# A change to a kernel

A Trainium2 kernel in Tile for eight cores. Each change is traced through the code before it is run; then its result is given, and at the end why.

## The inputs

From the reference program:

~~~python
D_MODEL = 1024
BATCH = 1
SEQ = 256
DEPTH = 2
GRID_W = 64
CTX_LEN = 256
EPS = 1e-6
ROPE_THETA = 10000.0
Q_BLOCK = 128
N_MOD = 6
CHUNK = 128
A_GROUPS = 4
A_WIDTH = 512
A_HEAD = A_WIDTH // A_GROUPS
B_WIDTH = 512
POOL_WINDOWS = (2, 4, 8, 16)
B_GROUP = B_WIDTH // len(POOL_WINDOWS)
AB_IN = 2 * A_WIDTH + B_WIDTH
AB_OUT = A_WIDTH + B_WIDTH
HEAD_DIM = 64
C_HEADS = 8
C_KV_HEADS = 2
C_Q = C_HEADS * HEAD_DIM
C_KV = C_KV_HEADS * HEAD_DIM
D_HEADS = 8
D_NOPE = 64
D_ROPE = 32
D_V = 64
Q_RANK = 384
KV_RANK = 256
OFF_KC = C_Q
OFF_VC = OFF_KC + C_KV
OFF_CQ = OFF_VC + C_KV
OFF_CKV = OFF_CQ + Q_RANK
OFF_KR = OFF_CKV + KV_RANK
CD_IN = OFF_KR + D_ROPE
CD_OUT = C_HEADS * HEAD_DIM + D_HEADS * D_V
D_FF = 2816
N_EXPERTS = 8
TOP_K = 2
D_FF_EXPERT = 2816
kernel_name = "hybrid_diffusion_prefix_trunk"
_drawn_inputs = setup_float32
def setup_float32(seed: int = 0) -> dict:
    key = jax.random.key(0)
    ks = iter(jax.random.split(key, 32))
    n_even = (DEPTH + 1) // 2
    n_odd = DEPTH // 2
    D = D_MODEL
    def nrm(shape, scale):
        return scale * jax.random.normal(next(ks), shape, jnp.float32)
    def gain(shape):
        return 1.0 + 0.1 * jax.random.normal(next(ks), shape, jnp.float32)
    return {
        "x": nrm((BATCH, SEQ, D), 1.0),
        "c": nrm((BATCH, D), 1.0),
        "ctx": nrm((BATCH, CTX_LEN, D), 1.0),
        "c_ctx": nrm((D,), 1.0),
        "ada_w": nrm((DEPTH, D, N_MOD * D), D ** -0.5),
        "ada_b": nrm((DEPTH, N_MOD * D), 0.02),
        "ab_w_in": nrm((n_even, D, AB_IN), D ** -0.5),
        "a_v_gain": gain((n_even, A_WIDTH)),
        "a_w_s": nrm((n_even, A_GROUPS, CHUNK, CHUNK), CHUNK ** -0.5),
        "a_b_s": gain((n_even, A_GROUPS, CHUNK)),
        "b_w_pool": nrm((n_even, len(POOL_WINDOWS), B_GROUP, B_GROUP), B_GROUP ** -0.5),
        "b_scale": gain((n_even, B_WIDTH)),
        "ab_w_out": nrm((n_even, AB_OUT, D), AB_OUT ** -0.5),
        "ffn_w_gate": nrm((n_even, D, D_FF), D ** -0.5),
        "ffn_w_up": nrm((n_even, D, D_FF), D ** -0.5),
        "ffn_w_down": nrm((n_even, D_FF, D), D_FF ** -0.5),
        "cd_w_in": nrm((n_odd, D, CD_IN), D ** -0.5),
        "c_q_gain": gain((n_odd, HEAD_DIM)),
        "c_k_gain": gain((n_odd, HEAD_DIM)),
        "d_cq_gain": gain((n_odd, Q_RANK)),
        "d_ckv_gain": gain((n_odd, KV_RANK)),
        "d_w_uq": nrm((n_odd, Q_RANK, D_HEADS * (D_NOPE + D_ROPE)), Q_RANK ** -0.5),
        "d_w_ukv": nrm((n_odd, KV_RANK, D_HEADS * (D_NOPE + D_V)), KV_RANK ** -0.5),
        "cd_w_out": nrm((n_odd, CD_OUT, D), CD_OUT ** -0.5),
        "moe_router": nrm((n_odd, D, N_EXPERTS), D ** -0.5),
        "moe_w_gate": nrm((n_odd, N_EXPERTS, D, D_FF_EXPERT), D ** -0.5),
        "moe_w_up": nrm((n_odd, N_EXPERTS, D, D_FF_EXPERT), D ** -0.5),
        "moe_w_down": nrm((n_odd, N_EXPERTS, D_FF_EXPERT, D), D_FF_EXPERT ** -0.5),
        "final_gain": gain((D,)),
    }
def setup_float32(seed=0):
    import zlib
    import numpy as np
    out = dict(_drawn_inputs(seed))
    spreads = {}
    factors = {'c_q_gain': 8.0, 'c_k_gain': 7.016, 'd_cq_gain': 3.794}
    for name, (base, spread) in spreads.items():
        noise = np.random.default_rng([zlib.crc32(name.encode()), seed]).standard_normal(out[name].shape)
        drawn = base * np.exp(spread * noise) if base else spread * noise
        out[name] = __import__('jax').numpy.asarray(drawn.astype(out[name].dtype))
    for name, factor in factors.items():
        out[name] = (out[name] * factor).astype(out[name].dtype)
    return out
def setup_inputs():
    return {k: jnp.asarray(v).astype(jnp.bfloat16) for k, v in setup_float32(0).items()}
~~~

## The kernel

This version passes the check below. Parts that the changes do not touch are left out, as marked.

~~~python
import numpy as np
import concourse.bass as bass
# ... lines 3 to 8 stand in the diff
AX = mybir.AxisListType
G = [list(range(8))]
A8 = ("core_a", "core_b", "hbm")
EPS = 1e-6
NE = 8
FS = 352
MT = [(0, 128), (128, 128), (256, 96)]
def input_shard_spec():
    return {
        "ada_w": (None, None, A8),
        "ada_b": (None, A8),
        "a_w_s": (None, None, ("core_b", "hbm"), None),
        "a_b_s": (None, None, ("core_b", "hbm")),
        "ffn_w_gate": (None, None, A8),
        "ffn_w_up": (None, None, A8),
        "ffn_w_down": (None, A8, None),
        "moe_w_gate": (None, None, None, A8),
        "moe_w_up": (None, None, None, A8),
        "moe_w_down": (None, None, A8, None),
    }
def _pool_table():
    t = np.zeros((8, 96, 4, 64), np.float32)
    for r in range(8):
        s = 32 * r - 8
        for g, w in enumerate((2, 4, 8, 16)):
            for i in range(32):
# ... lines 35 to 57 left out
        out[r, :32, 128:160] = np.concatenate([cd[sl], cd[sl]], 1)
        out[r, :32, 160:192] = np.concatenate([-sd[sl], sd[sl]], 1)
        out[r, 32:, 0:64] = 1.0
        out[r, 32:, 128:160] = 1.0
    return out
def kernel(tc, ins, outs):
    nc = tc.nc
    V, S, T, P = nc.vector, nc.scalar, nc.tensor, nc.gpsimd
    c_pool = nc.inline_tensor(_pool_table(), name="c_pool")
    c_rope = nc.inline_tensor(_rope_table(), name="c_rope")
    tri = np.triu(np.ones((128, 128), np.float32), 1)
    c_mat = nc.inline_tensor(np.concatenate([np.eye(128, dtype=np.float32), tri], 1), name="c_mat")
    es = []
    def sbpool(name, **kw):
        p = tc.sbuf_pool(name=name, bufs=1, **kw)
        es.append(p)
        return p.__enter__()
    wp = sbpool("wts")
    pers = sbpool("pers")
    cur = [pers]
    def phase(name):
        if cur[0] is not pers:
            es.pop().__exit__(None, None, None)
        cur[0] = sbpool(name, reuse_waits="tile") if name else pers
    psp = tc.psum_pool(name="ps", bufs=8)
# ... lines 83 to 89 stand in the diff
        p, n = dst.shape[0], int(np.prod(dst.shape[1:]))
        nrs[0] += 1
        x, y, t = (at([p, n], F32, f"rsq{a}{nrs[0]}") for a in "xyt")
        V.tensor_scalar_add(x[:], src, EPS)
        V.tensor_single_scalar(y[:].bitcast(I32), x[:].bitcast(I32), 1, OP.logical_shift_right)
        V.tensor_scalar(y[:].bitcast(I32), y[:].bitcast(I32), -1.0, float(0x5F3759DF), OP.mult, OP.add)
        for i in range(2):
            V.scalar_tensor_tensor(t[:], y[:], -0.5, y[:], OP.mult, OP.mult)
            V.tensor_mul(t[:], t[:], x[:])
            V.scalar_tensor_tensor(dst if i else y[:], t[:], 1.5, y[:], OP.add, OP.mult)
    def wt(shape, off, name):
        return wp.tile(shape, BF, name=name, tag=name, offset=off)
    def at(shape, dt, name, **kw):
        return (pers if name in PERS else cur[0]).tile(shape, dt, name=name, tag=name, **kw)
# ... lines 104 to 109 stand in the diff
    ch = nc.s_assert_within(128 * (pid // 4), 0, 128)
    own = nc.s_assert_within(32 * pid, 0, 224)
    vrow = at([49, 128], BF, "vrow")
    def vload(a, b, src):
        ld(out=vrow[a:b, :], in_=src.rearrange("(k p) -> k p", p=128))
    vload(0, 8, ins["c"][0, :])
    vload(8, 16, ins["c_ctx"][:])
    cm32 = at([128, 256], F32, "cm32")
    ld(out=cm32[:], in_=c_mat[:])
    tx = at([128, 1024], BF, "tx")
    tcx = at([128, 1024], BF, "tcx")
    th = at([96, 1024], BF, "th")
    ld(out=tx[:], in_=xd[0, bass.ds(ch, 128), :])
    ld(out=tcx[:], in_=cd_[0, bass.ds(ch, 128), :])
    for v, src in enumerate((xd, cd_)):
        ld(out=th[48 * v:48 * v + 8, :], in_=src[0, bass.ds(pre, 8), :])
        ld(out=th[48 * v + 8:48 * v + 40, :], in_=src[0, bass.ds(own, 32), :])
        ld(out=th[48 * v + 40:48 * v + 48, :], in_=src[0, bass.ds(post, 8), :])
    GU = 11328
    DN = 6144
    w_ada0 = wt([128, 8, 768], 40960, "w_ada0")
    w_in = [wt([128, 8, 512], 8192 * i, f"w_in{i}") for i in range(3)]
    w_out = wt([128, 8, 1024], 24576, "w_out")
    w_fg = wt([128, 8, FS], 5 * GU, "w_fg")
    w_fu = wt([128, 8, FS], 5 * GU + 5632, "w_fu")
    w_fd = wt([128, 3, 1024], 6 * GU, "w_fd")
    w_ada1 = wt([128, 8, 768], 6 * GU + DN, "w_ada1")
    w_cd = wt([128, 8, 1440], 8 * GU, "w_cd")
    w_co = wt([128, 8, 1024], 8 * GU + 23040, "w_co")
    w_uq = wt([128, 3, 768], 8 * GU + 39424, "w_uq")
    w_ukv = wt([128, 2, 1024], 8 * GU + 44032, "w_ukv")
    def kp(src):
# ... lines 142 to 148 stand in the diff
    vload(32, 36, ins["b_scale"][0, :])
    vload(36, 44, ins["final_gain"][:])
    vload(44, 47, ins["d_cq_gain"][0, :])
    vload(47, 49, ins["d_ckv_gain"][0, :])
# ... lines 153 to 159 stand in the diff
    ld(out=bsb[:], in_=ins["a_b_s"][0:1].flatten().partition_broadcast(128).rearrange("a (g p) -> a g p", g=4))
    wpl = at([128, 4, 128], BF, "wpl")
    ld(out=wpl[:], in_=ins["b_w_pool"][0].rearrange("g i o -> i g o"))
    ptf = at([96, 4, 64], F32, "ptf")
# ... lines 164 to 177 stand in the diff
    for i, nm in enumerate(("c_q_gain", "c_k_gain")):
        g = ins[nm][0:1, :].flatten().partition_broadcast(64)
        ld(out=gqk[:, 2 * i, :], in_=g)
        ld(out=gqk[:, 2 * i + 1, 0:32], in_=g[:, 32:64])
        ld(out=gqk[:, 2 * i + 1, 32:64], in_=g[:, 0:32])
# ... lines 183 to 202 stand in the diff
    V.memset(onesD[:], 1.0 / 1024)
    ones1 = at([128, 128], BF, "ones1")
    V.memset(ones1[:], 1.0)
    vt_ps = bank(BF)
    T.transpose(vt_ps[:, 0:16], vrow[0:16, :], ident[0:16, 0:16])
    ct = at([128, 16], F32, "ct")
    V.tensor_copy(ct[:], vt_ps[:, 0:16])
    cth = at([128, 16], F32, "cth")
    S.activation(cth[:], ct[:], ACT.Tanh, scale=0.5)
    V.tensor_scalar(cth[:], cth[:], 0.5, 0.5, OP.mult, OP.add)
    V.tensor_mul(ct[:], ct[:], cth[:])
    sil = at([128, 8, 4], BF, "sil")
    ctv = ct[:].rearrange("p (v k) -> p k v", v=2)
    V.tensor_copy(sil[:, :, 0:2], ctv)
    silf = at([128, 8, 2], F32, "silf")
    V.tensor_copy(silf[:], sil[:, :, 0:2])
    V.tensor_sub(sil[:, :, 2:4], ctv, silf[:])
    vr_ps = bank(BF)
    T.transpose(vr_ps[:, 0:49], vrow[0:49, :], ident[0:49, 0:49])
    vec = at([128, 49], F32, "vec")
    V.tensor_copy(vec[:], vr_ps[:, 0:49])
    vgain, bscale, fgain = vec[:, 28:32], vec[:, 32:36], vec[:, 36:44]
    cqg, ckvg = vec[:, 44:47], vec[:, 47:49]
    def ada_mods(l, w):
        ps = bank()
        pv = ps[:, 0:24].rearrange("p (i v) -> p i v", v=4)
        for i in range(6):
            for k in range(8):
                T.matmul(pv[:, i, :], w[:, k, 128 * i:128 * i + 128], sil[:, k, :], start=(k == 0), stop=(k == 7), skip_group_check=True)
        m = at([128, 6, 2], F32, f"mine{l}")
        t = at([128, 6, 2], F32, f"mt{l}")
        vb = vec[:, 16 + 6 * l:22 + 6 * l].unsqueeze(2).to_broadcast([128, 6, 2])
        V.tensor_add(t[:], pv[:, :, 2:4], vb)
        V.tensor_add(m[:], pv[:, :, 0:2], t[:])
        every = at([128, 8, 12], F32, f"mods{l}")
        gather(every[:], m[:].rearrange("p i v -> p (i v)"), "R p f -> S p R f")
        M = every[:].rearrange("p r (i v) -> p (r i) v", v=2)
        sc1 = at([128, 8, 2], F32, f"sc1_{l}")
        sc2 = at([128, 8, 2], F32, f"sc2_{l}")
        V.tensor_scalar_add(sc1[:], M[:, 8:16, :], 1.0)
        V.tensor_scalar_add(sc2[:], M[:, 32:40, :], 1.0)
        return dict(sh1=M[:, 0:8, :], sc1=sc1, g1=M[:, 16:24, :], sh2=M[:, 24:32, :], sc2=sc2, g2=M[:, 40:48, :])
    def xchg(out, in_, **kw):
        with tc.collective(replica_groups=G, shared_outs=[out], sems=1) as cc:
            (recv,) = cc.sems
            inc = cc.remote_dma_broadcast_einops(out, in_, remote_sem=recv, **kw)
            cc.wait_inc(recv, inc, acquire=[out])
    def gather(out, in_, pat, **kw):
        xchg(out, in_, repeat=pat, **kw)
    def a2a(out, in_, pat="R p S f -> S p R f"):
# ... lines 253 to 259 stand in the diff
    rst = at([128, 4], F32, "rst")
    rsq(rst[:], ms[:])
    xT = at([128, 8, 64], F32, "xT")
    pst = bank(BF)
    pv = pst[:].rearrange("p (k t) -> p k t", k=8)
# ... lines 265 to 288 stand in the diff
        for v in range(2):
# ... lines 290 to 296 stand in the diff
            T.matmul(ps[:], hC[:, k, v, :], w_in[1][:, k, :], start=(k == 0), stop=(k == 7))
        vf = at([128, 512], F32, f"vf{v}")
        S.activation(vf[:], ps[:], ACT.Gelu)
        S.activation(junk[:, 0:512], vf[:], ACT.Square, scale=512 ** -0.5, accum_out=ms2[:, v:v + 1])
        V.tensor_copy(vg[v][:], vf[:])
    rs2 = at([128, 2], F32, "rs2")
    rsq(rs2[:], ms2[:])
# ... lines 304 to 310 stand in the diff
    for g in range(4):
        for k in range(8):
# ... lines 313 to 319 stand in the diff
    psv = pss[:, 0:256].rearrange("p (g v t) -> p g v t", g=4, v=2)
    for g in range(4):
# ... lines 322 to 328 stand in the diff
    psp_ = bank()
# ... lines 330 to 336 stand in the diff
    for g in range(4):
        T.matmul(pyv[:, g, :], wpl[:, g, :], pool_t[:, g, :], start=True, stop=True, skip_group_check=True)
    V.tensor_mul(cat[:, 4:8, :], pyv, bscale.unsqueeze(2).to_broadcast([128, 4, 64]))
    tmp = at([128, 8, 64], F32, "tmp")
    def vb(a):
        return a.unsqueeze(3).to_broadcast([128, 8, 2, 32])
    def v4(a):
        return a.rearrange("p k (v t) -> p k v t", v=2)
    def resid(ps, g, n=64):
        pv = ps[:, 0:8 * n].rearrange("p (k t) -> p k t", k=8)
        if n == 64:
            V.tensor_mul(v4(tmp[:]), v4(pv), vb(g))
        else:
            V.tensor_mul(tmp[:, :, 0:32], pv, g[:, :, 0:1].to_broadcast([128, 8, 32]))
        V.tensor_add(xT[:, :, 0:n], xT[:, :, 0:n], tmp[:, :, 0:n])
    psm = bank()
    pm = psm[:].rearrange("p (k t) -> p k t", k=8)
    for j in range(8):
# ... lines 355 to 361 stand in the diff
        S.activation(sq[:, :, 0:n], xT[:, :, 0:n], ACT.Square)
        ps = bank()
        for k in range(8):
            T.matmul(ps[:, 0:n], onesD[:], sq[:, k, 0:n], start=(k == 0), stop=(k == 7))
        rsq(rb[:, 0:n], ps[:, 0:n])
        V.tensor_mul(hN[:, :, 0:n], xT[:, :, 0:n], rb[:, 0:n].unsqueeze(1).to_broadcast([128, 8, n]))
    def modul(out, sc, sh, n=64):
        if n == 64:
            V.tensor_mul(v4(hN[:]), v4(hN[:]), vb(sc[:]))
            V.tensor_add(v4(out[:]), v4(hN[:]), vb(sh))
        else:
# ... lines 373 to 386 stand in the diff
        for w, ps in ((w_fg, pg), (w_fu, pu_)):
            for k in range(8):
# ... lines 389 to 395 stand in the diff
            T.matmul(ps[:], w_fd[0:n, m, 128 * j:128 * j + 128], fact[0:n, m, :], start=(m == 0), stop=(m == 2))
        src = ps[:].rearrange("p (s t) -> p s t", s=8)
        if j % 2:
# ... lines 399 to 410 stand in the diff
    for h0, hn, gi in ((0, 8, 0), (8, 2, 2)):
# ... lines 412 to 418 stand in the diff
    for a, b in ((0, 512), (512, 1024), (1024, 1440)):
        ps = bank()
        for k in range(8):
            T.matmul(ps[0:64, 0:b - a], h1[:, k, :], w_cd[:, k, a:b], start=(k == 0), stop=(k == 7))
# ... lines 423 to 445 stand in the diff
    V.tensor_mul(sqr[:, :, 32:64], zqk[:, :, 0:32], tabs[:, 1, :, 32:64])
    V.tensor_mul(zqk, zqk, tabs[:, 0])
    V.tensor_add(pk[:, :, 0:64], zqk[:, 0:8], sqr[:, 0:8])
    V.tensor_add(pk[:, :, 64:128].rearrange("p (a b) d -> p a b d", a=2), zqk[:, 8:10].unsqueeze(2).to_broadcast([64, 2, 4, 64]),
                 sqr[:, 8:10].unsqueeze(2).to_broadcast([64, 2, 4, 64]))
    P.tensor_copy(pk[:, :, 128:192].rearrange("p (a b) d -> p a b d", a=2),
                  zs[:, 640:768].rearrange("p (a d) -> p a d", a=2).unsqueeze(2).to_broadcast([64, 2, 4, 64]))
    krr = at([64, 2, 32], F32, "krr")
    kr = zs[:, 1408:1440]
    V.tensor_mul(krr[:, 0, 0:16], kr[:, 16:32], rtb[:, 160:176])
    V.tensor_mul(krr[:, 0, 16:32], kr[:, 0:16], rtb[:, 176:192])
    V.tensor_mul(krr[:, 1, :], kr, rtb[:, 128:160])
    V.tensor_add(pk[:, :, 352:384], krr[:, 0:1, :].to_broadcast([64, 8, 32]), krr[:, 1:2, :].to_broadcast([64, 8, 32]))
    qd = at([64, 8, 96], F32, "qd")
    qdf = qd[:].rearrange("p h d -> p (h d)")
    for a, b in ((0, 384), (384, 768)):
        ps = bank()
        for k in range(3):
            T.matmul(ps[0:64, 0:384], cnT[:, k, :], w_uq[:, k, a:b], start=(k == 0), stop=(k == 2))
        S.copy(out=qdf[:, a:b], in_=ps[0:64, 0:384])
    P.tensor_copy(pk[:, :, 192:256], qd[:, :, 0:64])
    qr = at([64, 8, 32], F32, "qr")
    def rt(a, b):
        return rtb[:, a:b].unsqueeze(1).to_broadcast([64, 8, b - a])
    V.tensor_mul(qr[:, :, 0:16], qd[:, :, 80:96], rt(160, 176))
    V.tensor_mul(qr[:, :, 16:32], qd[:, :, 64:80], rt(176, 192))
    V.tensor_mul(qd[:, :, 64:96], qd[:, :, 64:96], rt(128, 160))
    V.tensor_add(pk[:, :, 256:288], qd[:, :, 64:96], qr[:])
    for a in range(2):
        ps = bank()
        for k in range(2):
            T.matmul(ps[0:64, :], cnT[:, 3 + k, :], w_ukv[:, k, 512 * a:512 * a + 512], start=(k == 0), stop=(k == 1))
# ... lines 478 to 498 stand in the diff
    for i, d in enumerate((64, 96)):
        sc = d ** -0.5
        for b in range(2):
            c = 2 * i + b
            ps = bank()
# ... lines 504 to 518 stand in the diff
                V.tensor_copy(prT[:], ptv[0:64])
            vo = 128 if i == 0 else 384
# ... lines 521 to 527 stand in the diff
    for j in range(8):
        for r in range(8):
            T.matmul(pm[:, j, :], w_co[:, r, 128 * j:128 * j + 128], ro[:, r, :], start=(r == 0), stop=(r == 7), skip_group_check=True)
    resid(psm, m1["g1"], 32)
    norm(32)
    modul(None, m1["sc2"], m1["sh2"], 32)
    rtf = at([128, 8, 8], F32, "rtf")
    V.tensor_copy(rtf[:], rtr[:])
# ... lines 536 to 547 stand in the diff
    top = at([32, 8], F32, "top")
    V.max(top[:], lg[:])
    nv0 = at([32, 2], F32, "nv0")
    V.tensor_scalar_mul(nv0[:, 0:1], top[:, 0:1], -1.0)
    ex = at([32, 8], F32, "ex")
    S.activation(ex[:], lg[:], ACT.Exp, bias=nv0[:, 0:1])
    S.activation(nv0[:, 1:2], top[:, 1:2], ACT.Exp, bias=nv0[:, 0:1])
    V.tensor_scalar_add(nv0[:, 1:2], nv0[:, 1:2], 1.0)
    V.reciprocal(nv0[:, 1:2], nv0[:, 1:2])
    V.scalar_tensor_tensor(lg[:], lg[:], top[:, 1:2], ex[:], OP.is_ge, OP.mult)
    V.tensor_scalar_mul(hm[:, 1024:1040].bitcast(F32), lg[:], nv0[:, 1:2])
    for e in range(NE):
        P.memset(w_dn[e][96:128, 2, :], 0.0)
        ld_down(w_dn[e], ins["moe_w_down"][0, e])
    phase("ph_moe")
    iota1 = at([128, 256], BF, "iota1")
# ... lines 564 to 570 stand in the diff
        bk = [mp.tile([128, 512], F32, name=f"bk{i}", tag=f"bk{i}") for i in range(8)]
        def half(i):
            return bk[i][:].rearrange("p (a n) -> p a n", a=2)
        for i in range(8):
            V.memset(bk[i][:], 0.0)
        gt = at([128, 2, 8], F32, "gt")
        V.tensor_copy(gt[:], hall[:, :, 1024:1040].bitcast(F32))
        mk = at([128, 2, 8], BF, "mk")
        V.tensor_scalar(mk[:], gt[:], 0.0, None, OP.is_gt)
        mkf = at([128, 2, 8], F32, "mkf")
        V.tensor_copy(mkf[:], mk[:])
        rkp = bk[7][:, 0:24].rearrange("p (a e) -> p a e", a=3)
        T.matmul(rkp[:, 0, :], triu[:], mk[:, 0, :], start=True, stop=True, skip_group_check=True)
        T.matmul(rkp[:, 1, :], ones1[:], mk[:, 0, :], start=True, stop=False, skip_group_check=True)
        T.matmul(rkp[:, 1, :], triu[:], mk[:, 1, :], start=False, stop=True, skip_group_check=True)
        T.matmul(rkp[:, 2, :], ones1[:], mk[:, 0, :], start=True, stop=False, skip_group_check=True)
        T.matmul(rkp[:, 2, :], ones1[:], mk[:, 1, :], start=False, stop=True, skip_group_check=True)
        r1 = at([128, 2, 8], F32, "r1")
        V.scalar_tensor_tensor(r1[:], rkp[:, 0:2, :], 1.0, mkf[:], OP.add, OP.mult)
        cnt = at([128, 8], F32, "cnt")
        V.tensor_copy(cnt[:], rkp[:, 2, :])
        cum = at([128, 9], F32, "cum")
        V.memset(cum[:, 0:1], 0.0)
        one8 = at([128, 8], F32, "one8")
        V.memset(one8[:], 1.0)
        V.tensor_tensor_scan(cum[:, 1:9], one8[:], cnt[:], 0.0, OP.mult, OP.add)
# ... lines 597 to 604 stand in the diff
        for e in range(NE):
            for b in range(2):
                V.tensor_scalar(pe_t[e][:, b, :], iota1[:], r1[:, b, e:e + 1], None, OP.is_equal)
        cp = at([128, 2, 8], F32, "cp")
        V.tensor_add(cp[:], r1[:], cum[:, 0:8].unsqueeze(1).to_broadcast([128, 2, 8]))
        V.tensor_mul(cp[:], cp[:], mkf[:])
        chi = at([128, 2, 4], F32, "chi")
        V.tensor_reduce(chi[:, :, 0:1], cp[:], AX.X, OP.max)
        V.tensor_reduce(chi[:, :, 1:2], cp[:], AX.X, OP.add)
        V.tensor_sub(chi[:, :, 1:2], chi[:, :, 1:2], chi[:, :, 0:1])
        V.tensor_tensor(cp[:], cp[:], chi[:, :, 0:1].to_broadcast([128, 2, 8]), OP.is_equal)
        V.tensor_mul(cp[:], cp[:], gt[:])
# ... lines 617 to 623 stand in the diff
            for e in range(NE):
                if nm == "pe":
                    eng.move_shape([eng.shape_register(e)], [[(1, ns[e])]])
                else:
                    eng.move_shape([eng.shape_register(e)], [[(1, ns[e])]])
                    eng.move_shape([eng.shape_register(8 + e)], [[(1, ns[e]), (256, 2)]])
            regs[nm] = [eng.shape_register(i) for i in range(16)]
        ost = [eng.value_load(ri[0:1, 8 + e:9 + e], min_val=0, max_val=512) for eng in (V, S) for e in range(NE)]
        hg = [at([128, 8, 256], BF, f"hg{i}") for i in range(2)]
        fa = at([128, NE, 3, 256], BF, "fa")
        def do_gather(e):
            for j in range(4):
                pb = half(j)
                for a in range(2):
                    k = 2 * j + a
                    for b in range(2):
                        T.matmul(pb[:, a, :].shape_from_register(regs["pe"][e]), hall[:, b, 128 * k:128 * k + 128],
                                 pe_t[e][:, b, :].shape_from_register(regs["pe"][e]), start=(b == 0), stop=(b == 1), skip_group_check=True)
                dst = hg[e % 2][:, 2 * j:2 * j + 2, :]
                if j % 2:
                    S.activation(dst.shape_from_register(regs["act"][8 + e]), pb.shape_from_register(regs["act"][8 + e]), ACT.Copy)
                else:
                    V.tensor_scalar(dst.shape_from_register(regs["dve"][8 + e]), pb.shape_from_register(regs["dve"][8 + e]), 1.0, None, OP.mult)
        sgm = [at([128, 256], F32, f"sgm{i}") for i in range(2)]
        def do_gu(e):
            for m, (o, n) in enumerate(MT):
                pb = half(4 + m)
                for a in range(2):
                    for k in range(8):
                        T.matmul(pb[:, a, :].shape_from_register(regs["pe"][e]), w_gu[e][:, (8 * a + k) * FS + o:(8 * a + k) * FS + o + 128],
                                 hg[e % 2][:, k, :].shape_from_register(regs["pe"][e]), start=(k == 0), stop=(k == 7), skip_group_check=True)
                s_ = sgm[m % 2]
                S.activation(s_[:], pb[:, 0, :], ACT.Silu)
                V.tensor_mul(fa[:, e, m, :], s_[:], pb[:, 1, :])
        do_gather(0)
        for e in range(NE):
# ... lines 660 to 674 stand in the diff
                q = 2 * ((2 * e + hf) % 3)
                for i in range(4):
                    j = 4 * hf + i
                    o_ = half(q + i // 2)[:, i % 2, :]
                    for m, (o, n) in enumerate(MT):
                        T.matmul(o_.shape_from_register(regs["pe"][e]), w_dn[e][:, m, 128 * j:128 * j + 128],
                                 fa[:, e, m, :].shape_from_register(regs["pe"][e]), start=(m == 0), stop=(m == 2), skip_group_check=True)
                for i in range(2):
                    dst = yc[hf][:, 2 * i:2 * i + 2, bass.ds(ost[8 * hf + e], 256)]
                    if hf:
                        S.copy(out=dst, in_=half(q + i))
                    else:
                        V.tensor_copy(dst, half(q + i))
# ... lines 688 to 703 stand in the diff
                T.matmul(pb, ys[:, s, 128 * j:128 * j + 128], smt[:, s, :], start=(s == 0), stop=(s == 3))
            src = pb.rearrange("p (b s t) -> p s t b", b=2, s=8)
            dst = part2[:, :, j, :].rearrange("p s (t b) -> p s t b", b=2)
            if j % 2:
# ... lines 708 to 718 stand in the diff
            T.matmul(bk[7][:, 0:32], onesD[:], sq[:, k, 0:32], start=(k == 0), stop=(k == 7))
# ... lines 720 to 731 stand in the diff
        p.__exit__(None, None, None)
~~~

## The check

Each version is built for the chip and then run in the instruction-level simulator with its race detector on. The run must end, and the outputs must be finite and agree with the reference within bounds. A version can fail by a data race, a semaphore race, a deadlock, NaN or inf, wrong values, a read of memory that it has not written, or a refusal by the build. The simulator fills memory that was never written with NaN and refuses most reads of bytes that still belong to an earlier tile. Tile gives a tile its slot at its first write; tiles of one tag take their slots in the order in which the code first writes them, while other ready work may be reordered; a deadlock over slots is found when the kernel is built. The race detector takes semaphore waits and drains, with what follows from them, as order. Queue order serves between TensorE's matmuls and transposes, except in the row-tile case below; on another engine it does not order a compute instruction's write after an earlier compute instruction's read, whatever the distance. It also counts as data races, when nothing orders them, two engines on one PSUM bank and 32-partition quadrant, reads included; two matmuls from different row tiles of one tiling mode into one bank and quadrant; and two Pool instructions in which different Q7 cores both read or both write the same 16 partitions, the cores being counted from each operand's start partition. A wait on an engine's compute instruction covers its earlier compute instructions. Most reads of SBUF or PSUM bytes last written under another tensor's name are refused, padding included.

## Change 1, to the kernel above

~~~diff
--- before.py
+++ after.py
@@ -3,6 +3,7 @@
 from concourse import mybir
 BF = mybir.dt.bfloat16
 F32 = mybir.dt.float32
+H = mybir.dt.float16
 I32 = mybir.dt.int32
 ACT = mybir.ActivationFunctionType
 OP = mybir.AluOpType
@@ -83,7 +84,7 @@
     pp = psp.__enter__()
     def bank(dt=F32):
         return pp.tile([128, 512 if dt == F32 else 1024], dt, name="bank", tag="bank")
-    PERS = set("vrow rtb gqk rtr ident triu onesD ones1 ct cth sil silf vec mine0 mine1 mt0 mt1 mods0 mods1 "
+    PERS = set("idh vrow rtb gqk rtr ident triu onesD ones1 ct cth sil silf vec mine0 mine1 mt0 mt1 mods0 mods1 "
                "sc1_0 sc2_0 sc1_1 sc2_1 xT tmp sq hN rb h2 h1 rtf hb hm lg top nv0 ex".split())
     nrs = [0]
     def rsq(dst, src):
@@ -104,6 +105,13 @@
     phase("ph_ab")
     pid = nc.sync.partition_id()
     ld = nc.sync.dma_start
+    bulk = []
+    SYNC = mybir.DependencyInfo(mybir.DependencyClass.Sync, mybir.DependencyReason.DATA)
+    def ldw(out, in_):
+        i = ld(out=out, in_=in_)
+        if len(bulk) >= 2:
+            tc.add_manual_dep(i.ins, bulk[-2].ins.name, SYNC, reason="bulk load depth")
+        bulk.append(i)
     xd, cd_ = ins["x"], ins["ctx"]
     pre = nc.s_assert_within(32 * pid - 8 + 8 * ((7 - pid) // 7), 0, 216)
     post = nc.s_assert_within(32 * pid + 32 - 8 * (pid // 7), 0, 248)
@@ -142,7 +150,7 @@
         return src.rearrange("(k p) n -> p k n", p=128)
     ada = ins["ada_w"]
     for h in range(2):
-        ld(out=w_ada0[:, 4 * h:4 * h + 4, :], in_=kp(ada[0, 512 * h:512 * h + 512, :]))
+        ldw(out=w_ada0[:, 4 * h:4 * h + 4, :], in_=kp(ada[0, 512 * h:512 * h + 512, :]))
     vload(16, 22, ins["ada_b"][0, :])
     vload(22, 28, ins["ada_b"][1, :])
     vload(28, 32, ins["a_v_gain"][0, :])
@@ -153,7 +161,7 @@
     win = ins["ab_w_in"]
     for i in (1, 2, 0):
         for h in range(2):
-            ld(out=w_in[i][:, 4 * h:4 * h + 4, :], in_=kp(win[0, 512 * h:512 * h + 512, 512 * i:512 * i + 512]))
+            ldw(out=w_in[i][:, 4 * h:4 * h + 4, :], in_=kp(win[0, 512 * h:512 * h + 512, 512 * i:512 * i + 512]))
     ws = at([32, 4, 128], BF, "ws")
     ld(out=ws[:], in_=ins["a_w_s"][0].rearrange("g p q -> p g q"))
     bsb = at([128, 4, 32], BF, "bsb")
@@ -164,14 +172,14 @@
     ld(out=ptf[:], in_=c_pool[bass.ds(pid, 1), :, :, :].rearrange("a p g t -> (a p) g t"))
     wo = ins["ab_w_out"]
     for h in range(2):
-        ld(out=w_out[:, 4 * h:4 * h + 4, :], in_=kp(wo[0, 512 * h:512 * h + 512, :]))
-    ld(out=w_fg[:], in_=kp(ins["ffn_w_gate"][0]))
-    ld(out=w_fu[:], in_=kp(ins["ffn_w_up"][0]))
+        ldw(out=w_out[:, 4 * h:4 * h + 4, :], in_=kp(wo[0, 512 * h:512 * h + 512, :]))
+    ldw(out=w_fg[:], in_=kp(ins["ffn_w_gate"][0]))
+    ldw(out=w_fu[:], in_=kp(ins["ffn_w_up"][0]))
     def ld_down(dst, src):
-        ld(out=dst[:, 0:2, :], in_=src[0:256, :].rearrange("(m p) n -> p m n", p=128))
-        ld(out=dst[0:96, 2, :], in_=src[256:352, :])
+        ldw(out=dst[:, 0:2, :], in_=src[0:256, :].rearrange("(m p) n -> p m n", p=128))
+        ldw(out=dst[0:96, 2, :], in_=src[256:352, :])
     ld_down(w_fd, ins["ffn_w_down"][0])
-    ld(out=w_ada1[:], in_=kp(ada[1]))
+    ldw(out=w_ada1[:], in_=kp(ada[1]))
     rtb = at([64, 192], F32, "rtb")
     ld(out=rtb[:], in_=c_rope[bass.ds(pid, 1), :, :].rearrange("a p t -> (a p) t"))
     gqk = at([64, 4, 64], BF, "gqk")
@@ -183,20 +191,22 @@
     rtr = at([128, 8, 8], BF, "rtr")
     ld(out=rtr[:], in_=kp(ins["moe_router"][0]))
     for h in range(2):
-        ld(out=w_cd[:, 4 * h:4 * h + 4, :], in_=kp(ins["cd_w_in"][0, 512 * h:512 * h + 512, :]))
-    ld(out=w_uq[:], in_=kp(ins["d_w_uq"][0]))
-    ld(out=w_ukv[:], in_=kp(ins["d_w_ukv"][0]))
+        ldw(out=w_cd[:, 4 * h:4 * h + 4, :], in_=kp(ins["cd_w_in"][0, 512 * h:512 * h + 512, :]))
+    ldw(out=w_uq[:], in_=kp(ins["d_w_uq"][0]))
+    ldw(out=w_ukv[:], in_=kp(ins["d_w_ukv"][0]))
     co = ins["cd_w_out"][0]
-    ld(out=w_co[0:64, :, :], in_=co[0:512, :].rearrange("(r p) n -> p r n", p=64))
-    ld(out=w_co[64:128, :, :], in_=co[512:1024, :].rearrange("(r p) n -> p r n", p=64))
+    ldw(out=w_co[0:64, :, :], in_=co[0:512, :].rearrange("(r p) n -> p r n", p=64))
+    ldw(out=w_co[64:128, :, :], in_=co[512:1024, :].rearrange("(r p) n -> p r n", p=64))
     w_gu = [wt([128, 16 * FS + 32], e * GU, f"w_gu{e}") for e in range(NE)]
     w_dn = [wt([128, 3, 1024], 8 * GU + e * DN, f"w_dn{e}") for e in range(NE)]
     for e in range(NE):
         P.memset(w_gu[e][:, 16 * FS:], 0.0)
         for a, nm in enumerate(("moe_w_gate", "moe_w_up")):
-            ld(out=w_gu[e][:, 8 * FS * a:8 * FS * a + 8 * FS].rearrange("p (k n) -> p k n", k=8), in_=kp(ins[nm][0, e]))
+            ldw(out=w_gu[e][:, 8 * FS * a:8 * FS * a + 8 * FS].rearrange("p (k n) -> p k n", k=8), in_=kp(ins[nm][0, e]))
     ident = at([128, 128], BF, "ident")
     V.tensor_copy(ident[:], cm32[:, 0:128])
+    idh = at([128, 128], H, "idh")
+    V.tensor_copy(idh[:], cm32[:, 0:128])
     triu = at([128, 128], BF, "triu")
     V.tensor_copy(triu[:], cm32[:, 128:256])
     onesD = at([128, 128], BF, "onesD")
@@ -253,7 +263,7 @@
         xchg(out, in_, rearrange=pat)
     ms = at([128, 4], F32, "ms")
     V.memset(ms[:], 1.0)
-    junk = at([128, 1024], BF, "junk")
+    junk = at([128, 1024], H, "junk")
     tiles = [(tx, 128), (tcx, 128), (th, 96)]
     for i, (t, n) in enumerate(tiles):
         S.activation(junk[0:n, :], t[0:n, :], ACT.Square, scale=1.0 / 32, accum_out=ms[0:n, i:i + 1])
@@ -265,24 +275,25 @@
     for k in range(8):
         T.transpose(pv[:, k, 0:96], th[:, 128 * k:128 * k + 128], ident[0:96, 0:96])
     V.tensor_copy(xT[:].rearrange("p k (v t) -> p k v t", v=2), pv[:, :, 0:96].rearrange("p k (v t) -> p k v t", v=2)[:, :, :, 8:40])
-    hC = at([128, 8, 2, 128], BF, "hC")
-    hH = at([128, 8, 2, 48], BF, "hH")
+    hC = at([128, 8, 2, 128], H, "hC")
+    hH = at([128, 8, 2, 48], H, "hH")
     for i, (t, n) in enumerate(tiles):
-        V.tensor_scalar_mul(t[0:n, :], t[0:n, :], rst[0:n, i:i + 1])
-        pst = bank(BF)
+        tn = at([128, 1024], H, f"tn{i}")
+        V.tensor_scalar_mul(tn[0:n, :], t[0:n, :], rst[0:n, i:i + 1])
+        pst = bank(H)
         pv = pst[:].rearrange("p (k t) -> p k t", k=8)
         for k in range(8):
-            T.transpose(pv[:, k, 0:n], t[0:n, 128 * k:128 * k + 128], ident[0:n, 0:n])
+            T.transpose(pv[:, k, 0:n], tn[0:n, 128 * k:128 * k + 128], idh[0:n, 0:n])
         if i < 2:
             S.copy(out=hC[:, :, i, :], in_=pv[:, :, 0:n])
         else:
             V.tensor_copy(hH[:], pv[:, :, 0:n].rearrange("p k (v t) -> p k v t", v=2))
-    wst = at([128, 4, 32], BF, "wst")
+    wst = at([128, 4, 32], H, "wst")
     pw = bank(BF)
     for g in range(4):
         T.transpose(pw[:, 32 * g:32 * g + 32], ws[:, g, :], ident[0:32, 0:32])
     V.tensor_copy(wst[:], pw[:, 0:128].rearrange("p (g t) -> p g t", g=4))
-    pt = at([96, 4, 64], BF, "pt")
+    pt = at([96, 4, 64], H, "pt")
     V.tensor_copy(pt[:], ptf[:])
     m0 = ada_mods(0, w_ada0)
     for k in range(8):
@@ -290,7 +301,7 @@
             for h_ in (hC, hH):
                 V.tensor_scalar(h_[:, k, v, :], h_[:, k, v, :], m0["sc1"][:, k, v:v + 1], m0["sh1"][:, k, v:v + 1], OP.mult, OP.add)
     ms2 = at([128, 2], F32, "ms2")
-    vg = [at([128, 512], BF, f"vg{v}") for v in range(2)]
+    vg = [at([128, 512], H, f"vg{v}") for v in range(2)]
     for v in range(2):
         ps = bank()
         for k in range(8):
@@ -304,7 +315,7 @@
     psz = bank()
     for k in range(8):
         T.matmul(psz[0:96, :], hH[:, k].rearrange("p v t -> p (v t)"), w_in[2][:, k, :], start=(k == 0), stop=(k == 7))
-    zb = at([96, 512], BF, "zb")
+    zb = at([96, 512], H, "zb")
     V.tensor_copy(zb[:], psz[0:96, :])
     psu = bank()
     pu = psu[:, 0:256].rearrange("p (g t) -> p g t", g=4)
@@ -313,7 +324,7 @@
             T.matmul(pu[:, g, :], w_in[0][:, k, 128 * g:128 * g + 128], hH[:, k, :, 8:40], start=(k == 0), stop=(k == 7), skip_group_check=True)
     ug = at([128, 4, 64], F32, "ug")
     S.activation(ug[:], pu, ACT.Gelu)
-    wsv = at([128, 2, 4, 32], BF, "wsv")
+    wsv = at([128, 2, 4, 32], H, "wsv")
     for v in range(2):
         V.tensor_scalar_mul(wsv[:, v], wst[:], rs2[:, v:v + 1])
     pss = bank()
@@ -322,7 +333,7 @@
         for v in range(2):
             T.matmul(psv[:, g, v, :], vg[v][:, 128 * g:128 * g + 128], wsv[:, v, g, :], start=True, stop=True, skip_group_check=True)
     sb = at([128, 4, 2, 32], F32, "sb")
-    cat = at([128, 8, 64], BF, "cat")
+    cat = at([128, 8, 64], H, "cat")
     for g in range(4):
         V.scalar_tensor_tensor(sb[:, g], psv[:, g], vgain[:, g:g + 1], bsb[:, g, :].unsqueeze(1).to_broadcast([128, 2, 32]), OP.mult, OP.add)
     V.tensor_mul(cat[:, 0:4, :], sb[:].rearrange("p g v t -> p g (v t)"), ug[:])
@@ -330,7 +341,7 @@
     ppv = psp_[:, 0:256].rearrange("p (g t) -> p g t", g=4)
     for g in range(4):
         T.matmul(ppv[:, g, :], zb[:, 128 * g:128 * g + 128], pt[:, g, :], start=True, stop=True, skip_group_check=True)
-    pool_t = at([128, 4, 64], BF, "pool_t")
+    pool_t = at([128, 4, 64], H, "pool_t")
     V.tensor_copy(pool_t[:], ppv)
     psy = bank()
     pyv = psy[:, 0:256].rearrange("p (g t) -> p g t", g=4)
@@ -355,7 +366,7 @@
         for k in range(8):
             T.matmul(pm[:, j, :], w_out[:, k, 128 * j:128 * j + 128], cat[:, k, :], start=(k == 0), stop=(k == 7), skip_group_check=True)
     resid(psm, m0["g1"])
-    sq = at([128, 8, 64], BF, "sq")
+    sq = at([128, 8, 64], H, "sq")
     hN = at([128, 8, 64], F32, "hN")
     rb = at([128, 64], F32, "rb")
     def norm(n=64):
@@ -373,14 +384,14 @@
             b = [128, 8, 32]
             V.tensor_mul(hN[:, :, 0:n], hN[:, :, 0:n], sc[:, :, 0:1].to_broadcast(b))
             V.tensor_add(hN[:, :, 0:n], hN[:, :, 0:n], sh[:, :, 0:1].to_broadcast(b))
-    h2 = at([128, 8, 64], BF, "h2")
+    h2 = at([128, 8, 64], H, "h2")
     norm()
     modul(h2, m0["sc2"], m0["sh2"])
     phase("ph_ffn")
-    H2 = at([128, 8, 512], BF, "H2")
+    H2 = at([128, 8, 512], H, "H2")
     gather(H2[:], h2[:].rearrange("p k t -> p (k t)"), "R p f -> S p R f")
     H2v = H2[:].rearrange("p r (k t) -> p r k t", k=8)
-    fact = at([128, 3, 512], BF, "fact")
+    fact = at([128, 3, 512], H, "fact")
     sg = at([128, 512], F32, "sg")
     for m, (o, n) in enumerate(MT):
         pg, pu_ = bank(), bank()
@@ -389,7 +400,7 @@
                 T.matmul(ps[0:n, :], w[:, k, o:o + n], H2v[:, :, k, :], start=(k == 0), stop=(k == 7))
         S.activation(sg[0:n, :], pg[0:n, :], ACT.Silu)
         V.tensor_mul(fact[0:n, m, :], sg[0:n, :], pu_[0:n, :])
-    part = at([128, 8, 8, 64], BF, "part")
+    part = at([128, 8, 8, 64], H, "part")
     for j in range(8):
         ps = bank()
         for m, (o, n) in enumerate(MT):
@@ -399,12 +410,12 @@
             S.copy(out=part[:, :, j, :], in_=src)
         else:
             V.tensor_copy(part[:, :, j, :], src)
-    fr = at([128, 8, 512], BF, "fr")
+    fr = at([128, 8, 512], H, "fr")
     a2a(fr[:], part[:].rearrange("p s j t -> p s (j t)"))
     m1 = ada_mods(1, w_ada1)
     psf = bank()
     for r in range(8):
-        T.matmul(psf[:], ident[:], fr[:, r, :], start=(r == 0), stop=(r == 7))
+        T.matmul(psf[:], idh[:], fr[:, r, :], start=(r == 0), stop=(r == 7))
     resid(psf, m0["g2"])
     phase("ph_l1")
     tabs = at([64, 2, 10, 64], F32, "tabs")
@@ -412,7 +423,7 @@
         for z in range(2):
             V.tensor_mul(tabs[:, z, h0:h0 + hn, :], rtb[:, 64 * z:64 * z + 64].unsqueeze(1).to_broadcast([64, hn, 64]),
                          gqk[:, gi + z, :].unsqueeze(1).to_broadcast([64, hn, 64]))
-    h1 = at([128, 8, 64], BF, "h1")
+    h1 = at([128, 8, 64], H, "h1")
     norm()
     modul(h1, m1["sc1"], m1["sh1"])
     zs = at([64, 1440], F32, "zs")
@@ -423,23 +434,23 @@
         S.copy(out=zs[:, a:b], in_=ps[0:64, 0:b - a])
     st1 = at([64, 12], F32, "st1")
     sqz = at([64, 10, 64], F32, "sqz")
-    junk = at([64, 384], BF, "junk1")
+    junk = at([64, 384], H, "junk1")
     zqk = zs[:, 0:640].rearrange("p (h d) -> p h d", d=64)
     S.activation(sqz[:], zqk, ACT.Square, scale=0.125)
     V.tensor_reduce(st1[:, 0:10], sqz[:], AX.X, OP.add)
     S.activation(junk[0:64, 0:384], zs[:, 768:1152], ACT.Square, scale=384 ** -0.5, accum_out=st1[:, 10:11])
     S.activation(junk[0:64, 0:256], zs[:, 1152:1408], ACT.Square, scale=1.0 / 16, accum_out=st1[:, 11:12])
     rsq(st1[:], st1[:])
-    cn = at([64, 640], BF, "cn")
+    cn = at([64, 640], H, "cn")
     V.tensor_scalar_mul(cn[:, 0:384], zs[:, 768:1152], st1[:, 10:11])
     V.tensor_scalar_mul(cn[:, 384:640], zs[:, 1152:1408], st1[:, 11:12])
-    pst = bank(BF)
+    pst = bank(H)
     pv = pst[:].rearrange("p (k t) -> p k t", k=16)
     for k in range(5):
-        T.transpose(pv[:, k, :], cn[:, 128 * k:128 * k + 128], ident[0:64, 0:64])
-    cnT = at([128, 5, 64], BF, "cnT")
+        T.transpose(pv[:, k, :], cn[:, 128 * k:128 * k + 128], idh[0:64, 0:64])
+    cnT = at([128, 5, 64], H, "cnT")
     V.tensor_mul(cnT[:], pv[:, 0:5, :], vec[:, 44:49].unsqueeze(2).to_broadcast([128, 5, 64]))
-    pk = at([64, 8, 448], BF, "pk")
+    pk = at([64, 8, 448], H, "pk")
     sqr = sqz
     V.tensor_mul(zqk, zqk, st1[:, 0:10].unsqueeze(2).to_broadcast([64, 10, 64]))
     V.tensor_mul(sqr[:, :, 0:32], zqk[:, :, 32:64], tabs[:, 1, :, 0:32])
@@ -478,21 +489,21 @@
         kv = ps[0:64, :].rearrange("p (h d) -> p h d", h=4)
         V.tensor_copy(pk[:, 4 * a:4 * a + 4, 288:352], kv[:, :, 0:64])
         S.copy(out=pk[:, 4 * a:4 * a + 4, 384:448], in_=kv[:, :, 64:128])
-    rk = at([64, 8, 448], BF, "rk")
+    rk = at([64, 8, 448], H, "rk")
     a2a(rk[:], pk[:])
     qT, kT = [], []
     for i, (qo, ko, d) in enumerate(((0, 64, 64), (192, 288, 96))):
-        pq, pk_ = bank(BF), bank(BF)
+        pq, pk_ = bank(H), bank(H)
         for r in range(8):
-            T.transpose(pq[0:d, 32 * r:32 * r + 32], rk[0:32, r, qo:qo + d], ident[0:32, 0:32])
-            T.transpose(pk_[0:d, 64 * r:64 * r + 64], rk[:, r, ko:ko + d], ident[0:64, 0:64])
-        q_ = at([d, 256], BF, f"qT{i}")
-        k_ = at([d, 512], BF, f"kT{i}")
+            T.transpose(pq[0:d, 32 * r:32 * r + 32], rk[0:32, r, qo:qo + d], idh[0:32, 0:32])
+            T.transpose(pk_[0:d, 64 * r:64 * r + 64], rk[:, r, ko:ko + d], idh[0:64, 0:64])
+        q_ = at([d, 256], H, f"qT{i}")
+        k_ = at([d, 512], H, f"kT{i}")
         V.tensor_copy(q_[:], pq[0:d, 0:256])
         S.copy(out=k_[:], in_=pk_[0:d, 0:512])
         qT.append(q_)
         kT.append(k_)
-    oT = at([128, 8, 32], BF, "oT")
+    oT = at([128, 8, 32], H, "oT")
     pso = bank()
     mx = at([128, 4], F32, "mx")
     sm = at([128, 4], F32, "sm")
@@ -504,15 +515,15 @@
             T.matmul(ps[:], qT[i][:, 128 * b:128 * b + 128], kT[i][:], start=True, stop=True)
             V.tensor_reduce(mx[:, c:c + 1], ps[:], AX.X, OP.max)
             V.tensor_scalar_mul(mx[:, c:c + 1], mx[:, c:c + 1], -sc)
-            pr = at([128, 512], BF, f"pr{c}")
+            pr = at([128, 512], H, f"pr{c}")
             S.activation(pr[:], ps[:], ACT.Exp, bias=mx[:, c:c + 1], scale=sc, accum_out=sm[:, c:c + 1])
             V.reciprocal(sm[:, c:c + 1], sm[:, c:c + 1])
             V.tensor_scalar_mul(pr[:], pr[:], sm[:, c:c + 1])
-            pt_ = bank(BF)
+            pt_ = bank(H)
             ptv = pt_[:].rearrange("p (r q) -> p r q", r=8)
             for r in range(8):
-                T.transpose(ptv[0:64, r, :], pr[:, 64 * r:64 * r + 64], ident[:])
-            prT = at([64, 8, 128], BF, f"prT{c}")
+                T.transpose(ptv[0:64, r, :], pr[:, 64 * r:64 * r + 64], idh[:])
+            prT = at([64, 8, 128], H, f"prT{c}")
             if b:
                 S.copy(out=prT[:], in_=ptv[0:64])
             else:
@@ -521,7 +532,7 @@
             for r in range(8):
                 T.matmul(pso[64 * i:64 * i + 64, 128 * b:128 * b + 128], rk[:, r, vo:vo + 64], prT[:, r, :], start=(r == 0), stop=(r == 7), skip_group_check=True)
         V.tensor_copy(oT[64 * i:64 * i + 64].rearrange("p r t -> p (r t)"), pso[64 * i:64 * i + 64, 0:256])
-    ro = at([128, 8, 32], BF, "ro")
+    ro = at([128, 8, 32], H, "ro")
     a2a(ro[:], oT[:])
     psm = bank()
     pm = psm[:, 0:256].rearrange("p (k t) -> p k t", k=8)
@@ -536,12 +547,12 @@
     psl = bank()
     for k in range(8):
         T.matmul(psl[0:32, 0:8], hN[:, k, 0:32], rtf[:, k, :], start=(k == 0), stop=(k == 7))
-    hb = at([128, 8, 32], BF, "hb")
+    hb = at([128, 8, 32], H, "hb")
     S.copy(out=hb[:], in_=hN[:, :, 0:32])
-    pst = bank(BF)
+    pst = bank(H)
     for k in range(8):
-        T.transpose(pst[0:32, 128 * k:128 * k + 128], hb[:, k, :], ident[:])
-    hm = at([32, 1040], BF, "hm")
+        T.transpose(pst[0:32, 128 * k:128 * k + 128], hb[:, k, :], idh[:])
+    hm = at([32, 1040], H, "hm")
     S.copy(out=hm[:, 0:1024], in_=pst[0:32, :])
     lg = at([32, 8], F32, "lg")
     V.tensor_copy(lg[:], psl[0:32, 0:8])
@@ -564,7 +575,7 @@
     P.iota(iota1[:], [[1, 256]], base=1, channel_multiplier=0, allow_small_or_imprecise_dtypes=True)
     iotaf = at([128, 512], F32, "iotaf")
     P.iota(iotaf[:], [[1, 512]], base=1, channel_multiplier=0, allow_small_or_imprecise_dtypes=True)
-    hall = at([128, 2, 1040], BF, "hall")
+    hall = at([128, 2, 1040], H, "hall")
     gather(hall[:], hm[:], "R (p b) f -> S (R p) b f", sizes={"b": 2})
     psp.__exit__(None, None, None)
     with tc.psum_pool(name="mps", bufs=1) as mp:
@@ -597,8 +608,8 @@
         ri = at([1, 16], I32, "ri")
         V.tensor_scalar_max(ri[:, 0:8], cnt[0:1, :], 1.0)
         V.tensor_copy(ri[:, 8:16], cum[0:1, 0:8])
-        smt = at([128, 4, 256], BF, "smt")
-        yc = [at([128, 4, 768], BF, f"yc{i}") for i in range(2)]
+        smt = at([128, 4, 256], H, "smt")
+        yc = [at([128, 4, 768], H, f"yc{i}") for i in range(2)]
         sub = tc.sbuf_pool(name="sub1", bufs=1, reuse_waits="tile")
         cur[0] = sub.__enter__()
         pe_t = [at([128, 2, 256], BF, f"pe{e}") for e in range(NE)]
@@ -617,7 +628,7 @@
         V.tensor_reduce(chi[:, :, 2:3], cp[:], AX.X, OP.add)
         V.tensor_reduce(chi[:, :, 3:4], gt[:], AX.X, OP.add)
         V.tensor_sub(chi[:, :, 3:4], chi[:, :, 3:4], chi[:, :, 2:3])
-        scm = at([128, 2, 512], BF, "scm")
+        scm = at([128, 2, 512], H, "scm")
         regs = {}
         for nm, eng in (("pe", T), ("act", S), ("dve", V)):
             ns = [eng.value_load(ri[0:1, e:e + 1], min_val=1, max_val=256) for e in range(NE)]
@@ -660,15 +671,15 @@
             if e + 1 < NE:
                 do_gather(e + 1)
             do_gu(e)
-        scl = sgm[0][:].bitcast(BF)
+        scl = sgm[0][:].bitcast(H)
         for b in range(2):
             V.tensor_scalar(scm[:, b, :], iotaf[:], chi[:, b, 0:1], chi[:, b, 2:3], OP.is_equal, OP.mult)
             V.tensor_scalar(scl, iotaf[:], chi[:, b, 1:2], chi[:, b, 3:4], OP.is_equal, OP.mult)
             V.tensor_add(scm[:, b, :], scm[:, b, :], scl)
-        b7 = bk[7][:].bitcast(BF).rearrange("p (s t) -> p s t", s=4)
+        b7 = bk[7][:].bitcast(H).rearrange("p (s t) -> p s t", s=4)
         for s in range(4):
             for b in range(2):
-                T.transpose(b7[:, s, 128 * b:128 * b + 128], scm[:, b, 128 * s:128 * s + 128], ident[:])
+                T.transpose(b7[:, s, 128 * b:128 * b + 128], scm[:, b, 128 * s:128 * s + 128], idh[:])
         S.copy(out=smt[:], in_=b7)
         for e in range(NE):
             for hf in range(2):
@@ -688,16 +699,16 @@
         sub.__exit__(None, None, None)
         sub = tc.sbuf_pool(name="sub2", bufs=1, reuse_waits="tile")
         cur[0] = sub.__enter__()
-        ys = at([128, 4, 1024], BF, "ys")
+        ys = at([128, 4, 1024], H, "ys")
         for s in range(4):
-            pb = bk[s % 2][:].bitcast(BF)
+            pb = bk[s % 2][:].bitcast(H)
             for j in range(8):
-                T.transpose(pb[:, 128 * j:128 * j + 128], yc[j // 4][:, j % 4, 128 * s:128 * s + 128], ident[:])
+                T.transpose(pb[:, 128 * j:128 * j + 128], yc[j // 4][:, j % 4, 128 * s:128 * s + 128], idh[:])
             if s % 2:
                 S.copy(out=ys[:, s, :], in_=pb)
             else:
                 V.tensor_copy(ys[:, s, :], pb)
-        part2 = at([128, 8, 8, 32], BF, "part2")
+        part2 = at([128, 8, 8, 32], H, "part2")
         for j in range(8):
             pb = bk[2 + j % 4][:, 0:256]
             for s in range(4):
@@ -708,11 +719,11 @@
                 S.copy(out=dst, in_=src)
             else:
                 V.tensor_copy(dst, src)
-        yr = at([128, 8, 256], BF, "yr")
+        yr = at([128, 8, 256], H, "yr")
         a2a(yr[:], part2[:].rearrange("p s j t -> p s (j t)"))
         psf = bk[6]
         for r in range(8):
-            T.matmul(psf[:, 0:256], ident[:], yr[:, r, :], start=(r == 0), stop=(r == 7))
+            T.matmul(psf[:, 0:256], idh[:], yr[:, r, :], start=(r == 0), stop=(r == 7))
         resid(psf, m1["g2"], 32)
         S.activation(sq[:, :, 0:32], xT[:, :, 0:32], ACT.Square)
         for k in range(8):
@@ -720,12 +731,13 @@
         rsq(rb[:, 0:32], bk[7][:, 0:32])
         V.tensor_mul(hN[:, :, 0:32], xT[:, :, 0:32], rb[:, 0:32].unsqueeze(1).to_broadcast([128, 8, 32]))
         V.tensor_mul(hb[:], hN[:, :, 0:32], fgain.unsqueeze(2).to_broadcast([128, 8, 32]))
-        pb = bk[0][:].bitcast(BF)
+        pb = bk[0][:].bitcast(H)
         for k in range(8):
-            T.transpose(pb[0:32, 128 * k:128 * k + 128], hb[:, k, :], ident[:])
-        S.copy(out=hm[:, 0:1024], in_=pb[0:32, :])
-        oall = at([32, 8, 1024], BF, "oall")
-        gather(oall[:], hm[:, 0:1024], "R p f -> S p R f")
+            T.transpose(pb[0:32, 128 * k:128 * k + 128], hb[:, k, :], idh[:])
+        hmo = at([32, 1024], BF, "hmo")
+        S.copy(out=hmo[:], in_=pb[0:32, :])
+        oall = wt([32, 8, 1024], 0, "oall")
+        gather(oall[:], hmo[:], "R p f -> S p R f")
         ld(out=outs[0][0].rearrange("(r p) f -> p r f", r=8), in_=oall[:])
         sub.__exit__(None, None, None)
     for p in reversed(es):
~~~

### Trace

1. Hunks in order.
- A name `H` for float16; `idh` joins `PERS`.
- `ldw` wraps `ld`, keeps the list `bulk`, and gives each load from the third on a Sync edge to `bulk[-2]`.
- The bulk weight loads (`w_ada0` to `w_co`, `w_gu`, and `w_dn` through `ld_down`) go through `ldw`.
- `idh` [128,128] is written from `cm32`.
- `junk`, `hC`, `hH`, `wst`, `pt`, `vg`, `zb`, `wsv`, `cat`, `pool_t`, `sq`, `h2` become float16. New `tn0..2` receive the normalised rows.
- FFN: `H2`, `fact`, `part`, `fr`. Layer 1: `h1`, `junk1`, `cn`, `cnT`, `pk`, `rk`, `qT`, `kT`, `oT`, `pr`, `prT`, `ro`, `hb`, `hm`.
- MoE: `hall`, `smt`, `yc`, `scm`, `scl`, `ys`, `part2`, `yr`, and PSUM bitcasts to `H`.
- The output goes through `hmo` (BF). `oall` moves from the sub2 pool to `wts` offset 0.

2. `ldw` by hand. The first call (`w_ada0` h=0) sees an empty list and adds no edge, as does the second. The third (`w_in[1]` h=0) gets an edge to `bulk[0]`. Could the edge point at a later load? `bulk.append(i)` follows the edge, so `bulk[-2]` is always two loads earlier. The call passes the new instruction as object and the old one by name. If the builder read it the other way, an early load would wait on a later one and the build would cycle. The printed API names the arguments from and to without spelling out which waits, so a small doubt remains.

3. Can the chain close a cycle with slot releases? `w_gu[0]` covers 0..11328 and needs `w_in[0]` (0..8192) and `w_in[1]` (8192..16384) released. Their readers need `w_in`, `w_ada0` and small loads, all earlier in the code. `w_gu[4]` covers 45312..56640 and waits for `w_ada0` (40960..53248). `w_gu[7]` covers 79296..90624 and waits for `w_ada1` (74112..86400), whose reader `ada_mods(1, w_ada1)` needs no bulk loads but earlier ones. `w_dn[0]` at 90624 follows the readers of `w_cd`. Every new edge points backwards in program order, and no release awaited depends on a later bulk load. The final store is a plain `ld` after all of them. No cycle is found.

4. `idh`: written by `V.tensor_copy(idh[:], cm32[:, 0:128])` before its first transpose. Ones and zeros are exact in float16. It sits in `pers`, so the end of ph_ab, which frees `cm32`, leaves it alive through the MoE.

5. Does each transpose keep one dtype? The `th` transposes into `bank(BF)` keep `ident`. The tile loop reads `tn`, writes `bank(H)` and uses `idh`. `ws` is BF with `pw = bank(BF)` and `ident`; `wst` converts on the copy. `cn`, `rk`, `pr`, `hb`, `scm`, `yc` are all H with an H output view and `idh`. `bank(H)` takes the 1024 branch: 2048 bytes, one bank. In `pv[:, k, 0:96]` each run has even length and starts on a word boundary (k*256 bytes). For `pq`, runs are 32 elements at 64-byte offsets; for `b7`, 128 elements. The PE's rule of two narrow slots per word therefore leaves every element at its own address. These writes are PE writes; VectorE and ScalarE only read the narrow PSUM data, which the Trainium skill (PSUM) allows.

6. `tn{i}`: n is 128, 128, 96, the tensor_scalar writes `tn[0:n, :]`, and the transpose reads exactly `[0:n]`. No unwritten row is read. `tx`, `tcx` and `th` are no longer overwritten, so the earlier Square and `xT` reads lose a write-after-read hazard.

7. Matmuls now mix dtypes: `hC` H with `w_in` BF, `onesD` BF with `sq` H, `hall` H with `pe_t` BF, `w_co` BF with `ro` H. Neither side is float32 alone. The Trainium skill does not say that 16-bit types must match; both are one-pass 2-byte operands accumulated in fp32. This is the least documented step. The router matmul stays F32 with F32.

8. Collectives: do both ends share a dtype? `h2`/`H2`, `part`/`fr`, `pk`/`rk`, `oT`/`ro`, `hm`/`hall`, `part2`/`yr` are H both sides; `hmo`/`oall` are BF both sides. The gate words `hm[:, 1024:1040].bitcast(F32)` remain 16 halves, that is 8 fp32 at byte 2048, aligned. They travel as a plain copy, are read only through `.bitcast(F32)`, and matmul slices of `hall` stop at 1024. A low half viewed as float16 may look like NaN, but no arithmetic reads it so.

9. Overflow past 65504? `sq` holds xT squared, needing |xT| above 255. Inputs are unit normal, and gated outputs stay in the tens at most. q/k gains of 8 and 7 give tens to perhaps low hundreds. `cnT` carries 3.794. `fact` is a product of two values of order one. `hg` and `fa` remain BF. `pr` is at most 1, and tiny probabilities lose nothing that matters. Precision rises from 8 to 11 bits.

10. Space. `wts` reaches 90624+8*6144 = 139776. Limit about 212,800 leaves about 73,000. `pers`: vrow 256, rtb 768, gqk 512, rtr 128, five matrices 1280, ct/cth/sil/silf 256, vec 224, mine/mt 256, mods 768, sc 256, xT+tmp 4096, sq 1024, hN 2048, rb 256, h1+h2 2048, rtf 256, hb 512, hm 2080, small 128: 17152. ph_moe: iotas 2560, hall 4160, small 416, smt 2048, yc 12288: 21472. sub1: pe 8192, cp/chi 96, scm 2048, hg 8192, fa 12288, sgm 2048: 32864. Sum 71488, with about 1,500 bytes left, growth being only 256. ph_ab gains 6144 on roughly 31 KB, which stays far below. sub2 drops 16384 and gains 2048.

11. `oall` at `wts` 0: [32,8,1024] BF is 16384 bytes, overlapping `w_gu[0]` and `w_gu[1]` (11328..22656). Their last readers are `do_gu(0)` and `do_gu(1)`. Could a fast peer write while this core still reads `w_gu[1]`? `shared_outs=[out]` makes the collective own the output, and peers wait for this core's ready signal, which follows the slot's release. Moreover each peer passes `a2a(yr[:], ...)` first, which needs this core's `part2`, made after all experts. The gather fills 32 rows × 8 × 1024 under the name `oall`, and `acquire=[out]` precedes the store. The store reads just those bytes.

12. `hmo` is written whole, [32,1024], by `S.copy(out=hmo[:], in_=pb[0:32, :])`, with `pb` an H view of `bk[0]`. `hb` is H there. `scl = sgm[0][:].bitcast(H)` is 512 wide, matching `iotaf`, and is written before the add.

13. Weighing: no fault follows from the printed lines. The remaining doubts are the edge's direction, mixed 16-bit operands and about 1,500 bytes of room. The riskiest new access is the remote write into `oall` over `w_gu[0..1]`, closed by `shared_outs=[out]` and the preceding `a2a(yr[:], ...)`. The forecast is a pass.

Verdict before the run: it passes the check (chance of passing: 83 in 100).

### Result

The version produced NaN or inf.

~~~text
concourse.bass_interp.WorkerFailure: Worker process crashed during simulation: 2 (exit code 1), 3 (exit code 1), 4 (exit code 1), 8 (exit code 1)
Worker 2 raised bass_rust.NonfiniteError: hm_1306 has 1 nan elements, 0.0030048076923076925%
(The other workers' errors are in this exception's `raised`, and on stderr.)
~~~

## Trying a fix

The message's NaN is in worker 2's `hm_1306`: 0.0030048 per cent is 1/33280, and 32*1040 is 33280, so the whole `hm` was read as float16. Only `gather(hall[:], hm[:], ...)` does that. `hm[:, 1024:1040].bitcast(F32)` holds eight fp32 gates; a low word with its five exponent bits set and a nonzero fraction is a float16 NaN. The change of `hm` and `hall` to `H` set it off, and step 8 dismissed it because no arithmetic reads those words. The repair has to move the row under a type in which every word is finite. Viewed as fp32, two finite halves stay finite: the upper half would need 0x7F80 or above, itself a float16 NaN. Both tiles therefore become F32 with `H` views. No other printed tile carries such words.

~~~diff
--- before.py
+++ after.py
@@ -553,5 +553,6 @@
     for k in range(8):
         T.transpose(pst[0:32, 128 * k:128 * k + 128], hb[:, k, :], idh[:])
-    hm = at([32, 1040], H, "hm")
+    hmf = at([32, 520], F32, "hm")
+    hm = hmf[:].bitcast(H)
     S.copy(out=hm[:, 0:1024], in_=pst[0:32, :])
     lg = at([32, 8], F32, "lg")
@@ -567,5 +568,5 @@
     V.reciprocal(nv0[:, 1:2], nv0[:, 1:2])
     V.scalar_tensor_tensor(lg[:], lg[:], top[:, 1:2], ex[:], OP.is_ge, OP.mult)
-    V.tensor_scalar_mul(hm[:, 1024:1040].bitcast(F32), lg[:], nv0[:, 1:2])
+    V.tensor_scalar_mul(hmf[:, 512:520], lg[:], nv0[:, 1:2])
     for e in range(NE):
         P.memset(w_dn[e][96:128, 2, :], 0.0)
@@ -576,6 +577,7 @@
     iotaf = at([128, 512], F32, "iotaf")
     P.iota(iotaf[:], [[1, 512]], base=1, channel_multiplier=0, allow_small_or_imprecise_dtypes=True)
-    hall = at([128, 2, 1040], H, "hall")
-    gather(hall[:], hm[:], "R (p b) f -> S (R p) b f", sizes={"b": 2})
+    hallf = at([128, 2, 520], F32, "hall")
+    hall = hallf[:].bitcast(H)
+    gather(hallf[:], hmf[:], "R (p b) f -> S (R p) b f", sizes={"b": 2})
     psp.__exit__(None, None, None)
     with tc.psum_pool(name="mps", bufs=1) as mp:
@@ -586,5 +588,5 @@
             V.memset(bk[i][:], 0.0)
         gt = at([128, 2, 8], F32, "gt")
-        V.tensor_copy(gt[:], hall[:, :, 1024:1040].bitcast(F32))
+        V.tensor_copy(gt[:], hallf[:, :, 512:520])
         mk = at([128, 2, 8], BF, "mk")
         V.tensor_scalar(mk[:], gt[:], 0.0, None, OP.is_gt)
~~~

The gather now reads 520 fp32 words per row: 512 pairs of finite halves and eight finite gates, so no NaN can be counted. Bytes, names, partitions and space stay the same, 2080 bytes per row on both ends. The matmuls still take float16 slices below 1024. New for `hm` and `hall` is slicing a view made by `bitcast`, as the kernel already does with `pb`. The stages after this gather, including `oall` over the expert weights, have not been shown to run, which leaves the main doubt. Chance of passing: 82 in 100.

The patched version passed the check.

The pass confirms that no non-finite word is counted once `hm` and `hall` are F32 tiles moved as fp32. It does not separate the declared dtype from the dtype of the access, since both changed; the patched version was not run on a chip. The same bytes go to the same places, so the patch only quiets the check. It gives up nothing of the change. Casting both operands of the `gather` to F32 alone was not tried.

## Why change 1 failed

The rule comes from the message: the checker can test the elements that an access reads, under the dtype in force, and the read of a collective like this `gather` counts too. The runs do not show whether that dtype is the tile's or the view's.

Before the change the same words were read as bf16, where eight exponent bits must be ones, about 1 pattern in 256. With about 64 non-zero gates per core, eight cores still give about two such halves expected. On this count the kernel before the change passed by its fixed values and not by design.

On a chip the push would copy the bytes, `gt` would read them back as fp32 and the matmul slices stop at 1024, so only the checker objects.

The trace in hindsight. Step 8 went wrong. It reached the very place and wrote "A low half viewed as float16 may look like NaN, but no arithmetic reads it so". It assumed that only arithmetic reads are tested for finite values, although the check lists NaN or inf as a way to fail without limiting it to the outputs. It also made no count: about 64 non-zero gates per core, times 1 in 32, gives about two non-finite halves per core, where bf16 gave about a quarter. The line `hm = at([32, 1040], H, "hm")`, beside the `.bitcast(F32)` write and the `gather` of the whole tile, gave the warning before the run.

Step 13 then left the point out of its remaining doubts. Step 9 looked for overflow only in computed values, not in packed ones.

The byte totals of step 10 recount correctly: 17152 + 21472 + 32864 = 71488, with about 1,500 left. The message comes from the simulation, so this version was built: its tiles fitted and no deadlock over slots was found. The patched version keeps the chain of loads, the mixed 16-bit matmuls and the place of `oall`, and it passed in full, which bears out steps 3, 10 and 11 and settles the doubt of step 7 for this check.

To carry over. When a tile that carries fp32 words through a bitcast changes its 16-bit dtype, check every read under the 16-bit dtype, collectives included. Count how often the raw halves form NaN or inf in the new format: five exponent bits in float16 against eight in bf16.
